# A change to a kernel

A Trainium2 kernel in raw Bass. Each change is traced through the code before it is run; then its result is given, and at the end why.

## The inputs

From the reference program:

~~~python
D_MODEL = 1024
BATCH = 1
SEQ = 256
DEPTH = 2
SSM_GROUP = 16
SSM_GROUPS = 32
SSM_WIDTH = SSM_GROUP * SSM_GROUPS
SSM_STATE = 64
N_HEADS = 8
HEAD_DIM = 64
V_DIM = 2 * HEAD_DIM
QK_WIDTH = N_HEADS * 2 * HEAD_DIM
ATTN_WIDTH = N_HEADS * V_DIM
Q_BLOCK = 128
ROPE_THETA = 10000.0
IN_COLS = SSM_WIDTH + 2 * QK_WIDTH + ATTN_WIDTH + 2 * D_MODEL
SPLITS = [SSM_WIDTH,
          SSM_WIDTH + QK_WIDTH,
          SSM_WIDTH + 2 * QK_WIDTH,
          SSM_WIDTH + 2 * QK_WIDTH + ATTN_WIDTH,
          SSM_WIDTH + 2 * QK_WIDTH + ATTN_WIDTH + D_MODEL]
D_FF = 2816
N_EXPERTS = 8
TOP_K = 2
N_DENSE = (DEPTH + 1) // 2
N_MOE = DEPTH // 2
EPS = 1e-6
SUBLN_EPS = 1e-5
kernel_name = 'hybrid_s5_diffattn_moe_trunk'
~~~

The reference program's inputs, by name, type and shape:

~~~text
x: float32 [1, 256, 1024]
positions: int32 [1, 256]
mix_norm: float32 [2, 1024]
w_in: float32 [2, 1024, 5632]
ssm_lambda_re: float32 [2, 32, 64]
ssm_lambda_im: float32 [2, 32, 64]
ssm_log_dt: float32 [2, 32]
ssm_b_re: float32 [2, 32, 64, 16]
ssm_b_im: float32 [2, 32, 64, 16]
ssm_c_re: float32 [2, 32, 16, 64]
ssm_c_im: float32 [2, 32, 16, 64]
ssm_d: float32 [2, 32, 16]
w_glu: float32 [2, 512, 512]
b_glu: float32 [2, 512]
lambda_q1: float32 [2, 64]
lambda_k1: float32 [2, 64]
lambda_q2: float32 [2, 64]
lambda_k2: float32 [2, 64]
subln: float32 [2, 128]
w_proj_ssm: float32 [2, 512, 1024]
w_proj_attn: float32 [2, 1024, 1024]
w_out: float32 [2, 1024, 1024]
ffn_norm: float32 [2, 1024]
dense_w_gate: float32 [1, 1024, 2816]
dense_w_up: float32 [1, 1024, 2816]
dense_w_down: float32 [1, 2816, 1024]
router_w: float32 [1, 1024, 8]
moe_w_gate: float32 [1, 8, 1024, 2816]
moe_w_up: float32 [1, 8, 1024, 2816]
moe_w_down: float32 [1, 8, 2816, 1024]
final_norm: float32 [1024]
~~~

## The kernel

This version passes the check below. Parts that the changes do not touch are left out, as marked.

~~~python
import math
from contextlib import ExitStack
import numpy as np
import concourse.bass as bass
from concourse import mybir
F32 = mybir.dt.float32
F32R = mybir.dt.float32r
BF16 = mybir.dt.bfloat16
I32 = mybir.dt.int32
U32 = mybir.dt.uint32
ALU = mybir.AluOpType
ACT = mybir.ActivationFunctionType
AX_X = mybir.AxisListType.X
P = 128
SEQ, D, DEPTH = 256, 1024, 2
NT = SEQ // P
KD = D // P
GROUPS, GCH, STATE = 32, 16, 64
PAIRS = GROUPS * STATE // P
SSM_W = GROUPS * GCH
CT = SSM_W // P
CHUNKS = PAIRS // 2
HEADS, HD = 8, 64
SCALE = HD ** -0.5
# ... lines 25 to 44 left out
PAIR_OF = [0, 1, 0, 1, 0, 1, 0, 0, 0, 0, 0, 0, 0, 1, 0, 1, 0, 1]
# ... lines 46 to 57 left out
    return 0.8 - 0.6 * math.exp(-0.3 * l)
FFN_SLOTS = [("g", 0), ("u", 0)]
for _j in range(NJ - 1):
    FFN_SLOTS += [("g", _j + 1), ("u", _j + 1), ("d", _j)]
FFN_SLOTS += [("d", NJ - 1)]
FFN_AT = {what: i for i, what in enumerate(FFN_SLOTS)}
ROUND_SLOTS = [("g", 0), ("u", 0), ("g", 1), ("u", 1)]
for _j in range(NJ - 2):
    ROUND_SLOTS += [("g", _j + 2), ("d", _j), ("u", _j + 2)]
ROUND_SLOTS += [("d", NJ - 2), ("d", NJ - 1)]
ROUND_AT = {what: i for i, what in enumerate(ROUND_SLOTS)}
# ... lines 69 to 74 stand in the diff
            return back
def mixer_mid(s):
    todo = []
    if s in (6, 8, 10, 12):
        todo.append(("qkT", (s - 4) // 2))
    if 0 <= s - 15 < HEADS:
        todo.append(("scores", s - 15))
    if 0 <= s - 16 < HEADS:
        todo.append(("wT", s - 16))
    return todo
def mixer_tail(s):
# ... lines 86 to 90 left out
    if 0 <= s - 2 < PAIRS:
# ... lines 92 to 109 left out
TR_AT = {what: n for n, what in enumerate(TR)}
ROUND_TR = ["ST"] + [f"act{j}" for j in range(NJ - 1)] + ["hs0", f"act{NJ - 1}", "hs1"]
def trunk(nc, t):
    ctx = ExitStack()
    with ctx:
        here = [(nc.sbuf_base + 63) // 64 * 64]
        def at(name, shape, dt, addr):
            return nc.alloc_sbuf_tensor_at(name, list(shape), dt, offset=addr)
# ... lines 118 to 122 left out
        def sb(name, shape, dt=F32):
            a = here[0]
            here[0] += size(shape, dt)
            return at(name, shape, dt, a)
        def room(nbytes):
            a = here[0]
            here[0] += nbytes
            return a
        def sem(name):
            return ctx.enter_context(nc.semaphore(name))
        x = sb("x_tok", [P, NT, D])
        hTh = sb("hT_hi", [P, KD, SEQ], F32R)
        hTl = sb("hT_lo", [P, KD, SEQ], F32R)
        raw = sb("w_raw", [P, NRAW, SLOT])
        wh = sb("w_hi", [P, NW, SLOT], F32R)
        wl = sb("w_lo", [P, NW, SLOT], F32R)
        ident = sb("ident", [P, P])
        identb = sb("identb", [P, P], BF16)
        maskb = sb("maskb", [P, P], BF16)
# ... lines 142 to 151 stand in the diff
        s5c = sb("s5_cos", [P, DEPTH, PAIRS])
        s5s = sb("s5_sin", [P, DEPTH, PAIRS])
        s5fr = sb("s5_fr", [P, DEPTH, PAIRS])
        s5fi = sb("s5_fi", [P, DEPTH, PAIRS])
        stat = sb("norm_stat", [P, 4])
        mean = sb("norm_mean", [P, 4])
        rstd = sb("norm_rstd", [P, 4])
        mx = sb("score_max", [P, 4])
        nb = sb("exp_bias", [P, 4])
        sm = sb("exp_sum", [P, 4])
        rs = sb("exp_rsum", [P, 4])
# ... lines 163 to 178 left out
        uT = at("uT", [P, CT, SEQ], F32, a_u)
        ySh = at("yS_hi", [P, CT, SEQ], F32R, a_yh)
        ySl = at("yS_lo", [P, CT, SEQ], F32R, a_yl)
        tab = at("s5_turns", [P, PAIRS, 2, SEQ], F32, a_tab)
        gs = at("gate_ssm", [P, NT, D], F32, a_tab)
        ga = at("gate_attn", [P, NT, D], F32, a_tab + 8192)
        yBh = at("yB_hi", [P, KD, SEQ], F32R, a_tab + 16384)
        yBl = at("yB_lo", [P, KD, SEQ], F32R, a_tab + 24576)
# ... lines 187 to 189 left out
        tt = at("s5_pool_tmp", [P, 2, SEQ], F32, a_tt)
        t12 = at("s5_dve_tmp", [P, 2, SEQ], F32, a_t12)
        tabt = at("turn_tmp_dve", [P, 8, P], F32, a_rr)
        tabp = at("turn_tmp_pool", [P, 8, P], F32, a_sr)
        gel = at("gelu_tmp", [P, CT, SEQ], F32, a_yl)
        gth = at("gelu_tanh", [P, CT, SEQ], F32, a_yh)
        glt = at("glu_tanh", [P, CT, SEQ], F32, a_rr)
        ropeA = at("rope_a", [P, 512], F32, a_att)
        ropeB = at("rope_b", [P, 512], F32, a_att + 2048)
        ropeC = at("rope_c", [P, 512], F32, a_att + 4096)
        prob = at("prob", [P, 2, 384], F32, a_att)
# ... lines 201 to 208 stand in the diff
        sg = at("silu_g", [P, NT, FB], F32, a_q + 2048)
        aTh = at("actT_hi", [P, 2, SEQ], F32R, a_q + 4096)
        aTl = at("actT_lo", [P, 2, SEQ], F32R, a_q + 6144)
        hsh = at("hsT_hi", [P, KD, P], F32R, a_k)
        hsl = at("hsT_lo", [P, KD, P], F32R, a_k + 4096)
        bTh = at("eactT_hi", [P, 2, 2, P], F32R, a_yl)
        bTl = at("eactT_lo", [P, 2, 2, P], F32R, a_yl + 2048)
        rawx = at("w_raw_more", [P, 1, SLOT], F32, a_tab + 8192)
        whx = [at("w_hi_more0", [P, 1, SLOT], F32R, a_rr), at("w_hi_more1", [P, 1, SLOT], F32R, a_tab + 16384)]
        wlx = [at("w_lo_more0", [P, 1, SLOT], F32R, a_rr + 8192), at("w_lo_more1", [P, 1, SLOT], F32R, a_tab + 24576)]
# ... lines 219 to 228 left out
        rw = rt("router_w", [P, KD, EXPERTS])
# ... lines 230 to 254 left out
        rF = rt("rounds_f", [P, 1])
        rI = rt("rounds", [P, 1], I32)
        iota128 = rt("iota128", [P, P])
        iotai = rt("iota_int", [P, P], I32)
        pcol = rt("place_now", [P, NT])
        gcol = rt("gate_now", [P, NT])
        sp_ = [a_k]
        def su(name, shape, dt=F32):
            a = sp_[0]
            sp_[0] += size(shape, dt)
# ... lines 265 to 281 stand in the diff
        q3 = su("ssm_q3", [P, DEPTH, PAIRS])
        q4 = su("ssm_q4", [P, DEPTH, PAIRS])
        Craw = at("s5_c_raw", [P, 2, PAIRS, GCH], F32, a_att)
        Ctmp = at("s5_c_tmp", [P, 2, PAIRS, GCH], F32, a_att + 2048)
        assert here[0] <= nc.sbuf_usable_end, (here[0], nc.sbuf_usable_end)
        assert mp[0] <= a_tab + 8192 and sp_[0] <= a_k + 8192
        PS = ctx.enter_context(nc.psum_tensor("psum", [P, 8, 512], F32))
        def bank(b):
# ... lines 290 to 299 stand in the diff
        s_tr, s_thi, s_trf = sem("tr_written"), sem("tr_hi_taken"), sem("tr_free")
        s_acc, s_accA, s_accV = sem("acc_written"), sem("acc_taken_act"), sem("acc_taken_dve")
        s_rope = sem("roped")
        s_bu, s_buf, s_scan, s_rot = sem("bu_written"), sem("bu_taken"), sem("scanned"), sem("turned_back")
        s_yc, s_yv = sem("y_products"), sem("y_taken")
        s_gsq, s_gin, s_gth, s_yg, s_ygh, s_ygl = (sem("gelu_square"), sem("gelu_inner"), sem("gelu_tanh_ready"),
                                                   sem("gelu_ready"), sem("yS_hi_ready"), sem("yS_lo_ready"))
        s_sc, s_nb, s_ex, s_w = sem("scores_written"), sem("exp_bias_ready"), sem("exp_ready"), sem("attn_w_ready")
        s_osq, s_ors, s_on = sem("o_squared"), sem("o_rstd_ready"), sem("o_normed")
        s_m = sem("m_ready")
        s_gu, s_sg, s_act = sem("gate_up_written"), sem("silu_ready"), sem("act_ready")
        s_lg, s_route = sem("exp_second_ready"), sem("routed")
        s_M = sem("choices_ready")
        s_S, s_ysb, s_scat, s_scatv = sem("select_ready"), sem("y_copied"), sem("scattered"), sem("scatter_taken")
        s_fin = sem("out_ready")
# ... lines 315 to 318 left out
        def used(seg, i, r=None):
            if seg in (0, 2):
# ... lines 321 to 323 left out
                mine = sum(1 for k in range(i + 1) if slot_block(k)[1] != slot_block(k)[2] - 1)
# ... lines 325 to 329 left out
            mine = sum(1 for k in range(i + 1) if slots[k][0] != "u")
# ... lines 331 to 373 left out
        def split_ahead(split, eng, seg, i):
            if i + AHEAD < SEG:
                split(eng, seg, i + AHEAD)
            elif seg < 2:
                split(eng, seg + 1, i + AHEAD - SEG)
        def parts(seg, i, k):
            return [a.rearrange("p (k n) -> p k n", k=k) for a in split_of(seg, i)]
        def round_split(split, eng, i, r):
            n = i + RAHEAD
            split(eng, 3, n % SEG, r, ahead=n >= SEG)
# ... lines 384 to 386 left out
            def do(self, ins):
                ins.then_inc(self.s, 1)
                self.n += 1
# ... lines 390 to 396 left out
        def _(sp):
            win = t["w_in"].rearrange("l (c p) n -> l p c n", p=P)
            wglu = t["w_glu"].rearrange("l (c p) n -> l p c n", p=P)
            wps = t["w_proj_ssm"].rearrange("l (c p) n -> l p c n", p=P)
            wpa = t["w_proj_attn"].rearrange("l (c p) n -> l p c n", p=P)
            wo = t["w_out"].rearrange("l (c p) n -> l p c n", p=P)
# ... lines 403 to 419 left out
                return (wpa if blk < WO0 else wo)[l, :, half, c:c + 512]
            def load(seg, i, src, r=None, ahead=False):
                if seg < 3:
                    before = seg * SEG + before_in(RAW_POS, i)
                    if before >= 0:
                        sp.wait_ge(s_lo, before + 1)
                elif r is PROLOGUE:
                    sp.wait_ge(s_lo, 3 * SEG + before_in(RAW_POS, i) + 1)
                else:
                    sp.wait_ge(s_lo, nslot(3, before_in(ROUND_POS, i) + (SEG + 1 if ahead else 1), r))
# ... lines 430 to 447 stand in the diff
                        src = ffn_src(t["dense_w_gate"], t["dense_w_up"], t["dense_w_down"], FFN_SLOTS[i], 0)
                    else:
# ... lines 450 to 456 stand in the diff
            moe = (t["moe_w_gate"], t["moe_w_up"], t["moe_w_down"])
            for i in range(RAHEAD):
                load(3, i, ffn_src(*moe, ROUND_SLOTS[i], 0), PROLOGUE)
            sp.wait_ge(s_route, 1)
            rounds = sp.value_load(rI[0:1, 0:1], min_val=EXPERTS, max_val=MAX_ROUNDS)
            with sp.Fori(0, rounds) as r:
                e = sp.value_load(eI[0:1, bass.ds(r, 1)], min_val=0, max_val=EXPERTS - 1)
                for i in range(RAHEAD, SEG):
                    load(3, i, ffn_src(*moe, ROUND_SLOTS[i], e), r)
                e = sp.value_load(eI[0:1, bass.ds(r + 1, 1)], min_val=0, max_val=EXPERTS - 1)
# ... lines 467 to 469 left out
            for q in range(NT):
                sp.wait_ge(s_fin, q + 1)
                sp.dma_start(o[:, q, :], outt[:, q, :]).then_inc(s_out, 16)
            sp.wait_ge(s_out, 16 * NT)
# ... lines 474 to 480 left out
        def double_turns(e, own, p0, w, tmp, n):
            T = tab[:, p0:p0 + 8]
            wr, wi = w[:, :, 0:1].to_broadcast([P, 8, n]), w[:, :, 1:2].to_broadcast([P, 8, n])
# ... lines 484 to 503 left out
        def _(pool):
# ... lines 505 to 514 left out
            nc.gpsimd.tensor_copy(identb[:, :], ident[:, :]).then_inc(s_const, 1)
            def rms_power(n, m, src, dst, k, scale, eps, got, tell):
                pool.wait_ge(got, n)
                own.do(nc.gpsimd.tensor_scalar(m[:, 0:k], src[:, 0:k], scale, eps, ALU.mult, ALU.add))
                own.settle()
                nc.gpsimd.tensor_tensor(dst[:, 0:k], m[:, 0:k], mhalf[:, 0:k], ALU.pow).then_inc(tell, 1)
# ... lines 521 to 549 left out
                        rms_power(HEADS * l + s - 16, oms, oss, ors, 2, 1.0 / P, SUB_EPS, s_osq, s_ors)
                rms_power(2 + 2 * l, mean, stat, rstd, NT, 1.0 / D, EPS, s_ss, s_rstd)
            own.do(nc.gpsimd.memset(below[:, :], 1.0))
            own.do(nc.gpsimd.iota(iotai[:, :], pattern=[[1, P]], base=0, channel_multiplier=0))
            own.settle()
            own.do(nc.gpsimd.memset(ones[:, :], 1.0))
            own.do(nc.gpsimd.tensor_copy(iota128[:, :], iotai[:, :]))
            own.do(nc.gpsimd.tensor_copy(iota8[:, :], iotai[:, 0:8]))
            nc.gpsimd.affine_select(out=below[:, :], in_=below[:, :], compare_op=ALU.is_gt, fill=0.0,
                                    base=0, pattern=[[1, P]], channel_multiplier=-1).then_inc(s_const, 1)
            rms_power(5, mean, stat, rstd, NT, 1.0 / D, EPS, s_ss, s_rstd)
# ... lines 561 to 575 stand in the diff
                    if q == NT - 1:
# ... lines 577 to 583 stand in the diff
            nc.scalar.activation(lame[:, :, :], lams[:, :, :], ACT.Exp).then_inc(s_trig, 1)
            act.wait_ge(s_ang, 2)
            NA = NT * 32
            own.do(nc.scalar.activation(sinT[:, :, :], angr[:, 0:NA].rearrange("p (t f) -> p t f", t=NT), ACT.Sin))
            nc.scalar.activation(s5s[:, :, :], angr[:, NA:].rearrange("p (l q) -> p l q", l=DEPTH), ACT.Sin).then_inc(s_trig, 1)
            own.do(nc.scalar.activation(cosT[:, :, :], angk[:, 0:NA].rearrange("p (t f) -> p t f", t=NT), ACT.Sin))
            nc.scalar.activation(s5c[:, :, :], angk[:, NA:].rearrange("p (l q) -> p l q", l=DEPTH), ACT.Sin).then_inc(s_trig, 1)
            act_split(act, 0, 0)
            act_split(act, 0, 1)
            def norm_hi(l, which):
                for g in range(4):
                    n = TR_AT[l, ("h1", "h2")[which], g]
                    act.wait_ge(s_tr, n + 1)
                    for kk in range(2):
                        k = 2 * g + kk
                        i = nc.scalar.activation(hTh[:, k, :], bank(4 + n % 2)[:, kk * 256:(kk + 1) * 256], ACT.Copy,
                                                 scale=gains[:, which, l, k:k + 1])
                        if kk:
# ... lines 602 to 609 stand in the diff
                    if s == 2:
                        for q in range(2):
                            act.wait_ge(s_acc, 2 * B0 + q + 1)
                            nc.scalar.activation(uT[:, 2 * q:2 * q + 2, :],
                                                 bank(q).rearrange("p (c n) -> p c n", c=2), ACT.Copy).then_inc(s_accA, 1)
                    if s in (12, 14):
                        b = 5 + (s - 12) // 2
                        for q in range(NT):
                            act.wait_ge(s_acc, 2 * (B0 + b) + q + 1)
                            nc.scalar.activation(v[:, q, (b - 5) * 512:(b - 4) * 512],
                                                 bank(2 * PAIR_OF[b] + q), ACT.Copy).then_inc(s_accA, 1)
                    if s in (16, 18, 20, 22):
                        b = 7 + (s - 16) // 2
                        dst = gs if b < 9 else ga
                        if s == 16:
                            act.wait_ge(s_rot, CHUNKS * l + 4)
                        for q in range(NT):
                            act.wait_ge(s_acc, 2 * (B0 + b) + q + 1)
                            nc.scalar.activation(dst[:, q, ((b - 7) % 2) * 512:((b - 7) % 2 + 1) * 512],
                                                 bank(q), ACT.Tanh, scale=0.5).then_inc(s_accA, 1)
                    if 0 <= s - 18 < HEADS:
# ... lines 631 to 634 left out
                        nc.scalar.activation(yBh[:, h, :], bank(4 + n % 2)[:, 0:256], ACT.Copy,
                                             scale=subg[:, l:l + 1]).then_inc(s_thi, 1)
# ... lines 637 to 642 left out
                    kt = (s - 9) // 4 if s in (9, 13, 17, 21) else None
                    if kt is not None:
                        act.wait_ge(s_yv, CT * l + kt + 1)
                        nc.scalar.activation(gel[:, kt, :], uT[:, kt, :], ACT.Square).then_inc(s_gsq, 1)
                    split_ahead(act_split, act, seg, s)
                    if kt is not None:
                        act.wait_ge(s_gin, CT * l + kt + 1)
                        nc.scalar.activation(gth[:, kt, :], gel[:, kt, :], ACT.Tanh, scale=math.sqrt(2 / math.pi)).then_inc(s_gth, 1)
                        act.wait_ge(s_yg, (CT + 1) * l + kt + 1)
                        nc.scalar.activation(ySh[:, kt, :], uT[:, kt, :], ACT.Copy, scale=0.5).then_inc(s_ygh, 1)
                    if s in (6, 8, 10, 12):
                        b = (s - 4) // 2
                        dst = qT if b < 3 else kT
                        for q in range(NT):
# ... lines 657 to 659 left out
                            nc.scalar.activation(dst[:, h0:h0 + 4, q * P:(q + 1) * P],
                                                 bank(4 + n % 2).rearrange("p (h n) -> p h n", h=4), ACT.Copy).then_inc(s_trf, 1)
                    if 0 <= s - 15 < HEADS:
# ... lines 663 to 666 left out
                        for q in range(NT):
                            n, off = (q + 1) * P, q * P
                            for c in range(2):
                                src = bank(2 + c)[:, (1 - q) * 256:(1 - q) * 256 + n]
                                i = nc.scalar.activation(prob[:, c, off:off + n], src, ACT.Exp, scale=SCALE,
# ... lines 672 to 674 left out
                    if s == 23:
                        for c in range(CT):
                            act.wait_ge(s_acc, 2 * (B0 + GLU) + c // 2 + 1)
                            i = nc.scalar.activation(glt[:, c, :], bank(c // 2)[:, (c % 2) * 256:(c % 2 + 1) * 256],
                                                     ACT.Tanh, scale=0.5, bias=bglu[:, l, c:c + 1])
                            if c % 2:
                                i.then_inc(s_accA, 1)
                        act.wait_ge(s_yg, (CT + 1) * (l + 1))
                        nc.scalar.activation(ySh[:, :, :], uT[:, :, :], ACT.Copy, scale=0.25).then_inc(s_ygh, 1)
# ... lines 684 to 692 left out
                if l == 1:
                    act.dma_start(rw[:, :, :], t["router_w"].rearrange("(c p) e -> p c e", p=P)).then_inc(s_rw, 16)
                    act.dma_start(gfin[:, :], t["final_norm"].rearrange("(o d) -> o d", o=1).to_broadcast([P, D])).then_inc(s_gf, 16)
# ... lines 696 to 715 left out
            def hs_hi(b, g):
                for kk in range(4):
                    k = 4 * g + kk
                    i = nc.scalar.activation(hsh[:, k, :], b[:, kk * P:(kk + 1) * P], ACT.Copy,
                                             scale=gains[:, 1, 1, k:k + 1])
# ... lines 721 to 754 left out
                for c in range(2):
                    nc.scalar.activation(ysb[:, c * 512:(c + 1) * 512], bank(c), ACT.Copy).then_inc(s_ysb, 1)
            act.wait_ge(s_xn, 6)
            norm_sums(3)
        @block.vector
        def _(dve):
            own = Own(dve, s_dve)
            V = nc.vector
            def norm(n):
                dve.wait_ge(s_rstd, n)
# ... lines 765 to 776 stand in the diff
            own.do(V.tensor_reduce(lams[:, :, :], lamp[:, :, :, :], AX_X, ALU.add))
            NA = NT * 32
            own.do(V.tensor_copy(posf[:, :], posi[:, :]))
            own.settle()
            for q in range(NT):
                own.do(V.tensor_scalar(ang[:, q * 32:(q + 1) * 32], invf[:, :], posf[:, q:q + 1], None, ALU.mult))
            dve.wait_ge(s_dt, 1)
            own.do(V.tensor_tensor(ang[:, NA:].rearrange("p (l q) -> p l q", l=DEPTH), lim[:, :, :], dtt[:, :, :], ALU.mult))
            V.tensor_tensor(q1[:, :, :], lre[:, :, :], dtt[:, :, :], ALU.mult).then_inc(s_ang, 1)
            own.settle()
# ... lines 787 to 803 left out
            def constants():
# ... lines 805 to 807 left out
                own.do(V.tensor_scalar(bglu[:, :, :], bglu[:, :, :], 0.5, None, ALU.mult))
                own.settle()
                for l in range(DEPTH):
                    own.do(V.tensor_scalar(nlam[:, l:l + 1], nlam[:, l:l + 1], -lam_init(l), None, ALU.add))
                    own.do(V.tensor_scalar(subg[:, l:l + 1], subg[:, l:l + 1], 1.0 - lam_init(l), None, ALU.mult))
# ... lines 813 to 817 left out
                own.do(V.tensor_tensor(f(q3), f(lre), f(lre), ALU.mult))
                own.do(V.tensor_tensor(f(q4), f(lim), f(lim), ALU.mult))
# ... lines 820 to 823 left out
                own.settle()
                own.do(V.tensor_tensor(f(s5fr), f(q1), f(lre), ALU.mult))
                own.do(V.tensor_tensor(f(q4), f(q2), f(lim), ALU.mult))
                own.do(V.tensor_tensor(f(s5fi), f(q2), f(lre), ALU.mult))
                own.do(V.tensor_tensor(f(q3), f(q1), f(lim), ALU.mult))
                own.settle()
                own.do(V.tensor_tensor(f(s5fr), f(s5fr), f(q4), ALU.add))
                own.do(V.tensor_tensor(f(s5fi), f(s5fi), f(q3), ALU.subtract))
                own.settle()
                own.do(V.tensor_tensor(f(s5fr), f(s5fr), f(dtt), ALU.mult))
# ... lines 834 to 840 stand in the diff
                own.do(V.tensor_tensor(Ctmp[:, 1], Craw[:, 1], fi, ALU.mult))
                own.settle()
                for g in range(2):
                    a, b = slice(g * 64, g * 64 + 64), slice(g * 16, g * 16 + 16)
                    own.do(V.tensor_tensor(Cre[a, :, b], Ctmp[a, 0], Ctmp[a, 1], ALU.subtract))
                own.settle()
                own.do(V.tensor_tensor(Ctmp[:, 0], Craw[:, 0], fi, ALU.mult))
                own.do(V.tensor_tensor(Ctmp[:, 1], Craw[:, 1], fr, ALU.mult))
                own.settle()
                own.do(V.tensor_scalar(Ctmp[:, 0], Ctmp[:, 0], -1.0, None, ALU.mult))
# ... lines 851 to 857 left out
            def lo_of(dst, src, hi, scale, last=True):
                i = V.scalar_tensor_tensor(dst, src, scale, hi.bitcast(F32), ALU.mult, ALU.subtract)
                if last:
                    i.then_inc(s_trf, 1)
            def norm_lo(l, which):
                for g in range(4):
# ... lines 864 to 866 left out
                    for kk in range(2):
                        k = 2 * g + kk
                        lo_of(hTl[:, k, :], bank(4 + n % 2)[:, kk * 256:(kk + 1) * 256], hTh[:, k, :],
                              gains[:, which, l, k:k + 1], last=bool(kk))
            def rope(l, b, q):
# ... lines 872 to 875 left out
                src = bank(2 * PAIR_OF[b] + q).rearrange("p (g h f) -> p g h f", g=8, h=2)
# ... lines 877 to 880 left out
                bc3 = lambda a: a.rearrange("p (g f) -> p g f", g=1).to_broadcast([P, 8, 32])
                own.do(V.tensor_tensor(Av[:, :, 0, :], src[:, :, 0, :], bc3(cs), ALU.mult))
                own.do(V.tensor_tensor(Av[:, :, 1, :], src[:, :, 1, :], bc3(cs), ALU.mult))
                own.do(V.tensor_tensor(Bv[:, :, 0, :], src[:, :, 1, :], bc3(ns), ALU.mult))
                V.tensor_tensor(Bv[:, :, 1, :], src[:, :, 0, :], bc3(sn), ALU.mult).then_inc(s_accV, 1)
# ... lines 886 to 891 left out
            def out_block(l, b):
                pair, cs = PAIR_OF[b], slice(block_column(b), block_column(b) + 512)
                for q in range(NT):
                    dve.wait_ge(s_acc, 2 * (BLOCK_COUNT * l + b) + q + 1)
                    src = bank(2 * pair + q)
                    if b < WO0:
                        g_ = gs if b in (PS0, PS0 + 2) else ga
                        i = V.scalar_tensor_tensor(g_[:, q, cs], g_[:, q, cs], 1.0, src, ALU.add, ALU.mult)
                    else:
                        i = V.tensor_tensor(x[:, q, cs], x[:, q, cs], src, ALU.add)
# ... lines 902 to 911 left out
            for l in range(DEPTH):
# ... lines 913 to 915 left out
                for s in range(SEG):
                    kt = (s - 9) // 4 if s in (9, 13, 17, 21) else None
                    if kt is not None:
                        dve.wait_ge(s_yc, CHUNKS * l + 2 * kt + 2)
                        V.scalar_tensor_tensor(uT[:, kt, :], uT[:, kt, :], dskip[:, l, kt:kt + 1],
                                               bank(7)[:, (kt % 2) * 256:(kt % 2 + 1) * 256],
# ... lines 922 to 945 left out
                    if kt is not None:
                        dve.wait_ge(s_gsq, CT * l + kt + 1)
                        own.do(V.tensor_scalar(gel[:, kt, :], gel[:, kt, :], 0.044715, 1.0, ALU.mult, ALU.add))
                        own.settle()
                        V.tensor_tensor(gel[:, kt, :], gel[:, kt, :], uT[:, kt, :], ALU.mult).then_inc(s_gin, 1)
                    if 0 <= s - 18 < HEADS:
# ... lines 952 to 956 left out
                        lo_of(yBl[:, h, :], bank(4 + n % 2)[:, 0:256], yBh[:, h, :], subg[:, l:l + 1])
# ... lines 958 to 964 left out
                    if kt is not None:
                        dve.wait_ge(s_gth, CT * l + kt + 1)
                        V.scalar_tensor_tensor(uT[:, kt, :], gth[:, kt, :], 1.0, uT[:, kt, :],
# ... lines 968 to 982 left out
                    if kt is not None:
                        dve.wait_ge(s_ygh, (CT + 1) * l + kt + 1)
                        V.scalar_tensor_tensor(ySl[:, kt, :], uT[:, kt, :], 0.5, ySh[:, kt, :].bitcast(F32),
# ... lines 986 to 990 left out
                    if 0 <= s - 3 < PAIRS:
                        p = s - 3
                        c, b = p // 2, (p // 2) % 2
                        dve.wait_ge(s_bu, PAIRS * l + p + 1)
# ... lines 995 to 1004 left out
                        dve.wait_ge(s_buf, PAIRS * l + p + 1)
# ... lines 1006 to 1008 left out
                        m = s5m[:, l, p:p + 1].to_broadcast([P, SEQ])
# ... lines 1010 to 1023 left out
                    if s == 23:
                        dve.wait_ge(s_accA, ACCA_L * (l + 1))
                        V.scalar_tensor_tensor(uT[:, :, :].rearrange("p c n -> p (c n)"), glt[:, :, :].rearrange("p c n -> p (c n)"), 1.0,
                                               uT[:, :, :].rearrange("p c n -> p (c n)"), ALU.add, ALU.mult).then_inc(s_yg, 1)
                        dve.wait_ge(s_ygh, (CT + 1) * (l + 1))
                        V.scalar_tensor_tensor(ySl[:, :, :].rearrange("p c n -> p (c n)"), uT[:, :, :].rearrange("p c n -> p (c n)"), 0.25,
# ... lines 1030 to 1095 left out
            dve.wait_ge(s_const, 2)
# ... lines 1097 to 1135 left out
            for k in range(3):
                for src, dst in ([(iota8[:, :], eF[:, 8 + k:9 + k])]
                                 + [(placed[:, q, :], placeR[:, q, 8 + k:9 + k]) for q in range(NT)]
                                 + [(G[:, q, :], gateR[:, q, 8 + k:9 + k]) for q in range(NT)]):
                    own.do(V.tensor_tensor(prod[:, :], ohr[:, k, :], src, ALU.mult))
                    own.settle()
                    own.do(V.tensor_reduce(dst, prod[:, :], AX_X, ALU.add))
# ... lines 1143 to 1160 left out
            def hs_lo(b, g):
                for kk in range(4):
                    k = 4 * g + kk
                    lo_of(hsl[:, k, :], b[:, kk * P:(kk + 1) * P], hsh[:, k, :],
                          gains[:, 1, 1, k:k + 1], last=(kk == 3))
# ... lines 1166 to 1224 left out
        def _(pe):
            mm = nc.tensor.matmul
            def mm3(out, lh, ll, rh, rl, start, stop):
                mm(out, lh, rh, start=start, stop=False)
                mm(out, ll, rh, start=False, stop=False)
                return mm(out, lh, rl, start=False, stop=stop)
# ... lines 1231 to 1238 left out
            def transposes(dst, srcs):
                for k, s in enumerate(srcs):
                    i = nc.tensor.transpose(dst[:, k * P:(k + 1) * P], s, ident[:, :])
                i.then_inc(s_tr, 1)
            def to_T(l, name, src):
                for g in range(4):
                    transposes(tr_bank(TR_AT[l, name, g]),
                               [src[:, q, k * P:(k + 1) * P] for k in (2 * g, 2 * g + 1) for q in range(NT)])
            def between(l, todo):
                for what, h in todo:
                    if what == "scores":
# ... lines 1250 to 1254 left out
                        for c in range(2):
                            for q in (1, 0):
                                n, off = (q + 1) * P, (1 - q) * 256
                                mm(bank(2 + c)[:, off:off + n], qT[c * 64:(c + 1) * 64, h, q * P:(q + 1) * P],
                                   kT[c * 64:(c + 1) * 64, h, 0:n], start=(q == 1), stop=False)
                                i = mm(bank(2 + c)[:, off + q * P:off + n], identb[:, :], maskb[:, :],
# ... lines 1261 to 1266 left out
                    elif what == "o":
# ... lines 1268 to 1272 left out
                        mm(b[:, 0:P], wT[:, 0:P], vh[0], start=True, stop=False)
                        mm(b[:, P:2 * P], wT[:, P:2 * P], vh[0], start=False, stop=False)
                        mm(b[:, P:2 * P], wT[:, 2 * P:3 * P], vh[1], start=False, stop=True).then_inc(s_tr, 1)
                    elif what == "oT":
                        b = tr_bank(TR_AT[l, "oT", h])
                        pe.wait_ge(s_on, HEADS * l + h + 1)
                        transposes(b, [osb[:, q * P:(q + 1) * P] for q in range(NT)])
                    elif what == "qkT":
                        for q in range(NT):
                            b = tr_bank(TR_AT[l, "qkT", 2 * h + q])
                            pe.wait_ge(s_rope, 8 * l + 2 * (h - 1) + q + 1)
                            src = ropeA if q == 0 else ropeC
                            transposes(b, [src[:, k * P:(k + 1) * P] for k in range(4)])
                    elif what == "bu":
# ... lines 1287 to 1298 stand in the diff
                        if h == 0:
                            pe.wait_ge(s_prep, l + 1)
                        if kt >= 2:
                            pe.wait_ge(s_yv, CT * l + kt - 1)
                        for k in range(2):
                            p = 2 * h + k
                            q = p % 4
                            o = PS[32 * q:32 * q + 32, 7, (kt % 2) * 256:(kt % 2 + 1) * 256]
                            mm(o, Cre[:, p, :], sr[:, h % 2, k, :], start=True, stop=False)
                            i = mm(o, Cin[:, p, :], ri[:, h % 2, k, :], start=False, stop=True)
# ... lines 1309 to 1314 left out
            def acc_free(l, b, q=1):
                if b in EVAC_BY_ACT:
                    pe.wait_ge(s_accA, ACCA_L * l + 2 * sum(1 for k in range(b) if k in EVAC_BY_ACT) + q + 1)
                else:
                    pe.wait_ge(s_accV, ACCV_L * l + 2 * sum(1 for k in range(b) if k not in EVAC_BY_ACT) + q + 1)
            pe.wait_ge(s_const, 1)
            for l in range(DEPTH):
# ... lines 1322 to 1325 left out
                for s in range(SEG):
# ... lines 1327 to 1334 left out
                    if blk == GLU:
                        pe.wait_ge(s_ygl, (CT + 1) * l + CT)
                    if blk == PS0:
                        pe.wait_ge(s_ygl, (CT + 1) * (l + 1))
# ... lines 1339 to 1344 left out
                    if blk in (U_BLOCK, GLU):
                        ah, al = (hTh, hTl) if blk == U_BLOCK else (ySh, ySl)
                        for c in range(CT):
# ... lines 1348 to 1359 left out
                            elif h < nh - 1 and c == CT - 1:
# ... lines 1361 to 1383 left out
                if l == 0:
# ... lines 1385 to 1388 left out
                    def gate_up2(j):
                        ig, iu = FFN_AT["g", j], FFN_AT["u", j]
                        for q in range(NT):
# ... lines 1392 to 1396 left out
                            for n, i_ in enumerate((ig, iu)):
                                if q == 0:
                                    pe.wait_ge(s_lo, nslot(1, i_) + 1)
                                H, L = parts(1, i_, KD)
                                for k in range(KD):
                                    i = mm3(bank(6 + q)[:, n * FB:(n + 1) * FB], hTh[:, k, tk], hTl[:, k, tk],
                                            H[:, k, :], L[:, k, :], start=(k == 0 and n == 0), stop=(k == KD - 1 and n == 1))
# ... lines 1404 to 1425 left out
            for q in range(NT):
                for k in range(KD):
                    for n, a in enumerate((hTh, hTl)):
                        i = mm(b[:, q * 8:(q + 1) * 8], a[:, k, q * P:(q + 1) * P].bitcast(F32), rw[:, k, :],
                               start=(q == 0 and k == 0 and n == 0), stop=(q == 1 and k == KD - 1 and n == 1))
# ... lines 1431 to 1433 left out
            mm(b[:, 0:8], below[:, :], M[:, 0, :], start=True, stop=False)
            mm(b[:, 8:16], ones[:, :], M[:, 0, :], start=False, stop=False)
            mm(b[:, 8:16], below[:, :], M[:, 1, :], start=False, stop=False)
            mm(b[:, 16:24], ones[:, :], M[:, 0, :], start=False, stop=False)
            mm(b[:, 16:24], ones[:, :], M[:, 1, :], start=False, stop=True).then_inc(s_tr, 1)
            pe.wait_ge(s_route, 1)
            def gather(b, g):
                for kk in range(4):
                    k = 4 * g + kk
                    for q in range(NT):
                        i = mm(b[:, kk * P:(kk + 1) * P], xn[:, q, k * P:(k + 1) * P], S[:, q, :],
# ... lines 1445 to 1451 left out
            with pe.Fori(0, rounds) as r:
                transposes(tr_bank_r(r, "ST"), [S[:, q, :] for q in range(NT)])
                pe.wait_ge(s_trf, r * R_TR + TR0)
                def up(i):
# ... lines 1456 to 1460 left out
                    H, L = parts(3, i, KD)
                    for k in range(KD):
                        m = mm3(bank(6 + j % 2)[:, n * FB:(n + 1) * FB], hsh[:, k, :], hsl[:, k, :],
                                H[:, k, :], L[:, k, :], start=(k == 0 and n == 0), stop=(k == KD - 1 and n == 1))
# ... lines 1465 to 1488 left out
                        if j == NJ - 1:
                            pe.wait_ge(s_S, r + 2)
                            gather(tr_bank_r(r, "hs0"), 0)
                            turn(j)
                            gather(tr_bank_r(r, "hs1"), 1)
                for q in range(NT):
                    for c in range(2):
                        if q == 0:
                            pe.wait_ge(s_ysb, r * 2 + (c + 1))
                        if q:
# ... lines 1499 to 1527 stand in the diff
    from concourse.bass_utils import run_bass_kernel_spmd
    nc = bacc.Bacc("TRN2", target_bir_lowering=False, num_devices=1)
    arrays, t = {}, {}
    given = {k: np.asarray(v) for k, v in inputs.items()}
    for name, lay in INPUTS.items():
        a = np.ascontiguousarray(lay(given))
        arrays[f"in_{name}"] = a
        t[name] = nc.dram_tensor(f"in_{name}", a.shape, mybir.dt.from_np(a.dtype), kind="ExternalInput").ap()
    t["out"] = nc.dram_tensor("out_trunk", (SEQ, D), F32, kind="ExternalOutput").ap()
    trunk(nc, t)
    r = run_bass_kernel_spmd(nc, [arrays], core_ids=[0])
    return r.results[0]["out_trunk"].reshape(1, SEQ, D)
~~~

## The check

Each version is built for the chip and then run in the instruction-level simulator with its race detector on. The run must end, and the outputs must be finite and agree with the reference within bounds. A version can fail by a data race, a semaphore race, a deadlock, NaN or inf, wrong values, a read of memory that it has not written, or a refusal by the build. The simulator fills memory that was never written with NaN and refuses most reads of bytes that still belong to an earlier tile. The race detector takes semaphore waits and drains, with what follows from them, as order. Queue order serves between TensorE's matmuls and transposes, except in the row-tile case below; on another engine it does not order a compute instruction's write after an earlier compute instruction's read, whatever the distance. It also counts as data races, when nothing orders them, two engines on one PSUM bank and 32-partition quadrant, reads included; two matmuls from different row tiles of one tiling mode into one bank and quadrant; and two Pool instructions in which different Q7 cores both read or both write the same 16 partitions, the cores being counted from each operand's start partition. A wait on an engine's compute instruction covers its earlier compute instructions. Most reads of SBUF or PSUM bytes last written under another tensor's name are refused, padding included.

## Change 1, to the kernel above

~~~diff
--- before.py
+++ after.py
@@ -69,6 +69,17 @@
 NR, RAHEAD = 5, 3
 ROUND_POS = [i % 5 if i < 25 else (i - 25) % 4 for i in range(SEG)]
 ROUND_USES = [ROUND_POS.count(p) for p in range(NR)]
+COLUMN_ARRAYS = [
+    ("norms", 2 * DEPTH * KD, lambda a: np.stack([by_chunk(a["mix_norm"], KD), by_chunk(a["ffn_norm"], KD)], 1)),
+    ("subln", DEPTH, lambda a: a["subln"].transpose(1, 0)),
+    ("b_glu", DEPTH * CT, lambda a: by_chunk(a["b_glu"], CT)),
+    ("ssm_d", DEPTH * CT, lambda a: by_chunk(a["ssm_d"], CT)),
+    ("lam_re", DEPTH * PAIRS, lambda a: by_chunk(a["ssm_lambda_re"], PAIRS)),
+    ("lam_im", DEPTH * PAIRS, lambda a: by_chunk(a["ssm_lambda_im"], PAIRS)),
+    ("log_dt", DEPTH * PAIRS, lambda a: np.repeat(a["ssm_log_dt"].reshape(DEPTH, PAIRS, 2).transpose(2, 0, 1), STATE, 0)),
+]
+COL_AT = {n: sum(k for _, k, _ in COLUMN_ARRAYS[:i]) for i, (n, _, _) in enumerate(COLUMN_ARRAYS)}
+COLUMNS = sum(k for _, k, _ in COLUMN_ARRAYS)
 def before_in(pos, i):
     for back in range(i - 1, i - 1 - SEG, -1):
         if pos[back % SEG] == pos[i]:
@@ -142,10 +153,15 @@
         cosT = sb("rope_cos", [P, NT, 32])
         sinT = sb("rope_sin", [P, NT, 32])
         nsinT = sb("rope_nsin", [P, NT, 32])
-        gains = sb("gains", [P, 2, DEPTH, KD])
-        subg = sb("subln_gain", [P, DEPTH])
-        bglu = sb("half_b_glu", [P, DEPTH, CT])
-        dskip = sb("ssm_d", [P, DEPTH, CT])
+        a_cols = here[0]
+        cols = sb("columns", [P, COLUMNS])
+        gains = at("gains", [P, 2, DEPTH, KD], F32, a_cols)
+        subg = at("subln_gain", [P, DEPTH], F32, a_cols + 4 * COL_AT["subln"])
+        bglu = at("half_b_glu", [P, DEPTH, CT], F32, a_cols + 4 * COL_AT["b_glu"])
+        dskip = at("ssm_d", [P, DEPTH, CT], F32, a_cols + 4 * COL_AT["ssm_d"])
+        lre = at("ssm_lre", [P, DEPTH, PAIRS], F32, a_cols + 4 * COL_AT["lam_re"])
+        lim = at("ssm_lim", [P, DEPTH, PAIRS], F32, a_cols + 4 * COL_AT["lam_im"])
+        ldt = at("ssm_ldt", [P, DEPTH, PAIRS], F32, a_cols + 4 * COL_AT["log_dt"])
         nlam = sb("minus_lambda", [P, DEPTH])
         mhalf = sb("minus_half", [P, 4])
         s5m = sb("s5_mag", [P, DEPTH, PAIRS])
@@ -201,8 +217,7 @@
         wT = at("attn_wT", [P, 384], F32, a_att + 3072)
         osq = sb("o_square_out", [P, 256])
         osb = at("o_tok", [P, 256], F32, a_att + 4608)
-        Bre = sb("s5_b_re", [P, CT, P])
-        Bim = sb("s5_b_im", [P, CT, P])
+        Bst = sb("s5_b", [P, 2, CT, P])
         Cre = sb("s5_c_re", [P, PAIRS, 32])
         Cin = sb("s5_c_nim", [P, PAIRS, 32])
         act_t = at("act_tok", [P, NT, FB], F32, a_q)
@@ -265,17 +280,16 @@
             return at(name, shape, dt, a)
         posi = su("positions_int", [P, NT], I32)
         posf = su("positions_f", [P, NT])
-        invf = su("inv_freq", [P, 32])
         ang = su("angle", [P, NT * 32 + DEPTH * PAIRS])
         angk = su("angle_turns", [P, NT * 32 + DEPTH * PAIRS])
         angr = su("angle_rest", [P, NT * 32 + DEPTH * PAIRS])
-        lamv = su("lambda_vecs", [P, 4, DEPTH, HD])
+        a_rows = sp_[0]
+        rows_ = su("rows", [P, 4 * DEPTH * HD + HD // 2])
+        lamv = at("lambda_vecs", [P, 4, DEPTH, HD], F32, a_rows)
+        invf = at("inv_freq", [P, HD // 2], F32, a_rows + 4 * 4 * DEPTH * HD)
         lamp = su("lambda_prod", [P, 2, DEPTH, HD])
         lams = su("lambda_sum", [P, 2, DEPTH])
         lame = su("lambda_exp", [P, 2, DEPTH])
-        lre = su("ssm_lre", [P, DEPTH, PAIRS])
-        lim = su("ssm_lim", [P, DEPTH, PAIRS])
-        ldt = su("ssm_ldt", [P, DEPTH, PAIRS])
         dtt = su("ssm_dt", [P, DEPTH, PAIRS])
         q1 = su("ssm_q1", [P, DEPTH, PAIRS])
         q2 = su("ssm_q2", [P, DEPTH, PAIRS])
@@ -290,10 +304,10 @@
             return PS[:, b, :]
         s_raw = [sem(f"raw_landed{p}") for p in range(NR)]
         s_hi, s_lo, s_used = sem("w_hi_ready"), sem("w_lo_ready"), sem("w_used")
-        s_x0, s_set, s_s5l, s_c, s_b = sem("x_landed"), sem("setup_landed"), sem("s5_landed"), sem("c_landed"), sem("b_landed")
+        s_x0, s_set, s_cols, s_c, s_b = sem("x_landed"), sem("rows_landed"), sem("columns_landed"), sem("c_landed"), sem("b_landed")
         s_gf, s_rw, s_out = sem("final_gain_landed"), sem("router_landed"), sem("out_stored")
         s_pool, s_dve, s_actc = sem("pool_step"), sem("dve_step"), sem("act_step")
-        s_const, s_bz = sem("constants_ready"), sem("b_zeroed")
+        s_const = sem("constants_ready")
         s_ang, s_trig, s_dt = sem("angles_ready"), sem("trig_ready"), sem("dt_ready")
         s_tabp, s_prep = sem("turns_by_pool"), sem("c_scaled")
         s_ss, s_rstd, s_xn = sem("norm_sum"), sem("norm_rstd_ready"), sem("x_normed_ready")
@@ -430,18 +444,9 @@
                 k = src.shape[1]
                 sp.dma_start(raw_of(seg, i).rearrange("p (k n) -> p k n", k=k), src).then_inc(landed(seg, i, 0)[0], 16)
             sp.dma_start(x[:, :, :], t["x"].rearrange("(t p) d -> p t d", p=P)).then_inc(s_x0, 16)
-            sp.dma_start(lre[:, :, :], t["lam_re"]).then_inc(s_s5l, 16)
-            sp.dma_start(lim[:, :, :], t["lam_im"]).then_inc(s_s5l, 16)
-            for g in range(2):
-                sp.dma_start(ldt[g * 64:(g + 1) * 64, :, :],
-                             t["log_dt"][g:g + 1].to_broadcast([64, DEPTH, PAIRS])).then_inc(s_s5l, 16)
             def load_s5(l):
-                for dst, name in ((Bre, "b_re"), (Bim, "b_im")):
-                    for g in range(8):
-                        src = t[name][l].rearrange("(k c) s -> c k s", k=CT)[16 * g:16 * g + 16]
-                        sp.dma_start(dst[16 * g:16 * g + 16, :, (g % 2) * 64:(g % 2) * 64 + 64], src).then_inc(s_b, 16)
-                sp.dma_start(Craw[:, 0], t["c_re"][l]).then_inc(s_c, 16)
-                sp.dma_start(Craw[:, 1], t["c_im"][l]).then_inc(s_c, 16)
+                sp.dma_start(Bst[:, :, :, :], t["s5_b"][l]).then_inc(s_b, 16)
+                sp.dma_start(Craw[:, :, :, :], t["s5_c"][l]).then_inc(s_c, 16)
             for seg in range(3):
                 for i in range(SEG):
                     if seg == 1:
@@ -450,7 +455,6 @@
                         src = mixer_src(seg // 2, i)
                     load(seg, i, src)
                     if (seg, i) == (0, 1):
-                        sp.wait_ge(s_bz, 1)
                         load_s5(0)
                     if (seg, i) == (1, 4):
                         load_s5(1)
@@ -561,15 +565,9 @@
         @block.scalar
         def _(act):
             own = Own(act, s_actc)
-            act.dma_start(gains[:, 0], t["mix_norm"]).then_inc(s_set, 16)
-            act.dma_start(gains[:, 1], t["ffn_norm"]).then_inc(s_set, 16)
-            act.dma_start(subg[:, :], t["subln"]).then_inc(s_set, 16)
-            act.dma_start(bglu[:, :, :], t["b_glu"]).then_inc(s_set, 16)
-            act.dma_start(dskip[:, :, :], t["ssm_d"]).then_inc(s_set, 16)
+            act.dma_start(cols[:, :], t["columns"]).then_inc(s_cols, 16)
+            act.dma_start(rows_[:, :], t["rows"].to_broadcast([P, 4 * DEPTH * HD + HD // 2])).then_inc(s_set, 16)
             act.dma_start(posi[:, :], t["positions"]).then_inc(s_set, 16)
-            act.dma_start(invf[:, :], t["inv_freq"].rearrange("(o f) -> o f", o=1).to_broadcast([P, 32])).then_inc(s_set, 16)
-            for n, name in enumerate(("lambda_q1", "lambda_k1", "lambda_q2", "lambda_k2")):
-                act.dma_start(lamv[:, n], t[name].rearrange("(o l) d -> o l d", o=1).to_broadcast([P, DEPTH, HD])).then_inc(s_set, 16)
             def norm_sums(n):
                 for q in range(NT):
                     i = nc.scalar.activation(outsq[:, q, :], x[:, q, :], ACT.Square, accum_out=stat[:, q:q + 1])
@@ -577,7 +575,7 @@
                         i.then_inc(s_ss, 1)
             act.wait_ge(s_x0, 16)
             norm_sums(0)
-            act.wait_ge(s_s5l, 64)
+            act.wait_ge(s_cols, 16)
             nc.scalar.activation(dtt[:, :, :], ldt[:, :, :], ACT.Exp).then_inc(s_dt, 1)
             act.wait_ge(s_ang, 1)
             own.do(nc.scalar.activation(s5m[:, :, :], q1[:, :, :], ACT.Exp))
@@ -602,8 +600,6 @@
                             i.then_inc(s_thi, 1)
             for l in range(DEPTH):
                 seg = 2 * l
-                if l == 0:
-                    act.wait_ge(s_set, 16 * 11)
                 norm_hi(l, 0)
                 B0 = BLOCK_COUNT * l
                 for s in range(SEG):
@@ -765,12 +761,10 @@
                 for q in range(NT):
                     i = V.tensor_scalar(xn[:, q, :], x[:, q, :], rstd[:, q:q + 1], None, ALU.mult)
                 i.then_inc(s_xn, 1)
-            own.do(V.memset(Bre[:, :, :], 0.0))
             own.do(V.memset(Cre[:, :, :], 0.0))
             own.do(V.memset(Cin[:, :, :], 0.0))
-            V.memset(Bim[:, :, :], 0.0).then_inc(s_bz, 1)
             norm(1)
-            dve.wait_ge(s_set, 16 * 11)
+            dve.wait_ge(s_set, 32)
             own.do(V.tensor_tensor(lamp[:, 0], lamv[:, 0], lamv[:, 1], ALU.mult))
             own.do(V.tensor_tensor(lamp[:, 1], lamv[:, 2], lamv[:, 3], ALU.mult))
             own.settle()
@@ -834,7 +828,7 @@
                 own.do(V.tensor_tensor(f(s5fi), f(s5fi), f(dtt), ALU.mult))
                 own.settle()
             def scale_c(l):
-                dve.wait_ge(s_c, 32 * (l + 1))
+                dve.wait_ge(s_c, 16 * (l + 1))
                 fr = s5fr[:, l, :].rearrange("p (q o) -> p q o", o=1).to_broadcast([P, PAIRS, GCH])
                 fi = s5fi[:, l, :].rearrange("p (q o) -> p q o", o=1).to_broadcast([P, PAIRS, GCH])
                 own.do(V.tensor_tensor(Ctmp[:, 0], Craw[:, 0], fr, ALU.mult))
@@ -1287,12 +1281,12 @@
                         kt, q = h // 4, h % 4
                         if h == 0:
                             pe.wait_ge(s_accA, ACCA_L * l + 2)
-                            pe.wait_ge(s_b, 256 * (l + 1))
+                            pe.wait_ge(s_b, 16 * (l + 1))
                         if h or l:
                             pe.wait_ge(s_buf, PAIRS * l + h)
                         rows = slice(32 * q, 32 * q + 32)
-                        mm(bank(6)[:, 0:256], Bre[rows, kt, :], uT[rows, kt, :], start=True, stop=False)
-                        mm(bank(6)[:, 256:512], Bim[rows, kt, :], uT[rows, kt, :], start=False, stop=True).then_inc(s_bu, 1)
+                        mm(bank(6)[:, 0:256], Bst[rows, 0, kt, :], uT[rows, kt, :], start=True, stop=False)
+                        mm(bank(6)[:, 256:512], Bst[rows, 1, kt, :], uT[rows, kt, :], start=False, stop=True).then_inc(s_bu, 1)
                     elif what == "y":
                         pe.wait_ge(s_rot, CHUNKS * l + h + 1)
                         kt = h // 2
@@ -1499,29 +1493,31 @@
                             pe.wait_ge(s_scatv, r * 4 + (c + 1))
                         mm(bank(2 + c), ST[:, q * P:(q + 1) * P], ysb[:, c * 512:(c + 1) * 512],
                            start=True, stop=True).then_inc(s_scat, 1)
+def by_chunk(a, n):
+    return a.reshape(DEPTH, n, P).transpose(2, 0, 1)
+def inv_freq():
+    return (10000.0 ** (-np.arange(0, HD, 2, dtype=np.float32) / HD)).astype(np.float32).reshape(1, -1)
+def wide_b(b):
+    w = np.zeros((DEPTH, P, CT, P), b.dtype)
+    v = b.transpose(0, 1, 3, 2).reshape(DEPTH, CT, P // GCH, GCH, STATE)
+    for g in range(P // GCH):
+        w[:, g * GCH:(g + 1) * GCH, :, (g % 2) * STATE:(g % 2 + 1) * STATE] = v[:, :, g].transpose(0, 2, 1, 3)
+    return w
 INPUTS = {
     "x": lambda a: a["x"].reshape(SEQ, D),
     "positions": lambda a: a["positions"].reshape(NT, P).transpose(1, 0),
-    "mix_norm": lambda a: a["mix_norm"].reshape(DEPTH, KD, P).transpose(2, 0, 1),
-    "ffn_norm": lambda a: a["ffn_norm"].reshape(DEPTH, KD, P).transpose(2, 0, 1),
-    "subln": lambda a: a["subln"].transpose(1, 0),
-    "b_glu": lambda a: a["b_glu"].reshape(DEPTH, CT, P).transpose(2, 0, 1),
-    "ssm_d": lambda a: a["ssm_d"].reshape(DEPTH, CT, P).transpose(2, 0, 1),
-    "lam_re": lambda a: a["ssm_lambda_re"].reshape(DEPTH, PAIRS, P).transpose(2, 0, 1),
-    "lam_im": lambda a: a["ssm_lambda_im"].reshape(DEPTH, PAIRS, P).transpose(2, 0, 1),
-    "log_dt": lambda a: a["ssm_log_dt"].reshape(DEPTH, PAIRS, 2).transpose(2, 0, 1),
-    "b_re": lambda a: a["ssm_b_re"].transpose(0, 1, 3, 2).reshape(DEPTH, SSM_W, STATE),
-    "b_im": lambda a: a["ssm_b_im"].transpose(0, 1, 3, 2).reshape(DEPTH, SSM_W, STATE),
-    "c_re": lambda a: a["ssm_c_re"].reshape(DEPTH, PAIRS, 2, GCH, STATE).transpose(0, 2, 4, 1, 3).reshape(DEPTH, P, PAIRS, GCH),
-    "c_im": lambda a: a["ssm_c_im"].reshape(DEPTH, PAIRS, 2, GCH, STATE).transpose(0, 2, 4, 1, 3).reshape(DEPTH, P, PAIRS, GCH),
-    "inv_freq": lambda a: (10000.0 ** (-np.arange(0, HD, 2, dtype=np.float32) / HD)).astype(np.float32),
+    "columns": lambda a: np.concatenate([lay(a).reshape(P, -1) for _, _, lay in COLUMN_ARRAYS], 1),
+    "rows": lambda a: np.concatenate([a["lambda_q1"].reshape(1, -1), a["lambda_k1"].reshape(1, -1),
+                                      a["lambda_q2"].reshape(1, -1), a["lambda_k2"].reshape(1, -1), inv_freq()], 1),
+    "s5_b": lambda a: np.stack([wide_b(a["ssm_b_re"]), wide_b(a["ssm_b_im"])], 2),
+    "s5_c": lambda a: np.stack([a[n].reshape(DEPTH, PAIRS, 2, GCH, STATE).transpose(0, 2, 4, 1, 3)
+                                .reshape(DEPTH, P, PAIRS, GCH) for n in ("ssm_c_re", "ssm_c_im")], 2),
     "router_w": lambda a: a["router_w"].reshape(D, EXPERTS),
     "moe_w_gate": lambda a: a["moe_w_gate"].reshape(EXPERTS, D, FF),
     "moe_w_up": lambda a: a["moe_w_up"].reshape(EXPERTS, D, FF),
     "moe_w_down": lambda a: a["moe_w_down"].reshape(EXPERTS, FF, D),
 }
-for _n in ("w_in", "w_glu", "w_proj_ssm", "w_proj_attn", "w_out", "lambda_q1", "lambda_k1", "lambda_q2", "lambda_k2",
-           "dense_w_gate", "dense_w_up", "dense_w_down", "final_norm"):
+for _n in ("w_in", "w_glu", "w_proj_ssm", "w_proj_attn", "w_out", "dense_w_gate", "dense_w_up", "dense_w_down", "final_norm"):
     INPUTS[_n] = (lambda n: lambda a: a[n])(_n)
 def kernel(**inputs):
     import concourse.bacc as bacc
~~~

### Trace

1. Hunks in order.
- `COLUMN_ARRAYS`, `COL_AT`, `COLUMNS`: host-side layout and offsets.
- `cols` is a new tensor, and `gains`, `subg`, `bglu`, `dskip`, `lre`, `lim`, `ldt` become separate `at(...)` tensors over its bytes.
- `Bre`/`Bim` become `Bst` [P, 2, CT, P].
- `rows_` is new in the setup area, with `lamv` and `invf` over it; the old `lre`, `lim`, `ldt` leave that area.
- Semaphores: `s_s5l` becomes `s_cols`, `s_bz` goes.
- SP: the `lre`/`lim`/`ldt` loads go; `load_s5` is two DMAs; the wait on `s_bz` goes.
- ACT: three DMAs replace eleven; `act.wait_ge(s_cols, 16)` replaces 64 on `s_s5l`; the wait of 16 * 11 on `s_set` goes.
- DVE: memsets of `Bre`, `Bim` go; `s_set` 32; `s_c` 16 * (l + 1).
- PE: `s_b` 16 * (l + 1), operands from `Bst`.
- Host: `by_chunk`, `inv_freq`, `wide_b`, `INPUTS`.

2. Column layout. Widths are norms 2*2*8 = 32, subln 2, b_glu 8, ssm_d 8, and lam_re, lam_im, log_dt 2*16 = 32 each, in all 146. `COL_AT` gives 0, 32, 34, 42, 50, 82, 114. `by_chunk` yields [128, 2, n]; stacking the norms on axis 1 yields [128, 2, 2, 8], which is the `gains` layout. For log_dt, [2, 2, 16] repeated 64 times on axis 0 yields 128 rows, with g=0 on 0..63, as the two removed DMAs placed it. The last alias starts at byte 456 and ends at 584 = 4*146. Every offset is a multiple of 4, so values and alignment agree. The lambdas name `by_chunk` before its definition, but are called only in `kernel`.

3. Row layout. Four arrays of 2*64 make 512, plus 32 frequencies, in all 544 = `4 * DEPTH * HD + HD // 2`. `invf` begins at byte 2048. The source is (1, 544) broadcast to [128, 544]; a repeating DMA source is allowed. Shapes agree.

4. Does `Bst` hold zeros where the memset used to put them? `wide_b` starts from `np.zeros` [2, 128, 4, 128] and fills rows 16g..16g+15 at columns (g % 2)*64. For g=0 columns 0..63, for g=3 columns 64..127, for g=7 rows 112..127 and columns 64..127: the same blocks as the removed SP loop. The stack on axis 2 makes `t["s5_b"][l]` [128, 2, 4, 128], matching the destination, and one DMA covers the whole tensor. So the `s_bz` pair has no remaining purpose; its only printed wait and increment are both gone. `s5_c` [l] is [128, 2, 16, 16], matching `Craw`.

5. Semaphore counts. Each layer has one DMA on `s_b` and one on `s_c`, so 16 then 32 match `16 * (l + 1)`. Can layer 1's increments meet layer 0's wait? `load_s5(1)` is issued at (1, 4) behind a wait on `s_lo`, and the former 256 and 32 counts depended on the same position. The layer 0 DMA is issued at (0, 1), long before, and the slot waits up to (1, 4) depend on weight slots whose use follows segment 0's matmuls. The exact lines of `used` are left out, but the placement is unchanged and `Craw`/B were overwritten there already. `s_set` has two DMAs, rows and positions: 32 is the full total of both. `s_cols` has one DMA and a wait of 16.

6. Does each reader of the column bytes come after the DMA? ACT waits on `s_cols` before its first use, so `norm_hi` at l=0, which reads `gains`, follows on the same engine without the removed wait. DVE reads `lim` and `lre` after `dve.wait_ge(s_dt, 1)`, and `s_dt` is incremented by the ACT instruction behind the `s_cols` wait. Later DVE reads of `gains`, `bglu`, `subg`, `dskip` are behind that wait. In time, the order holds.

7. Under which name were those bytes written? The first printed writer is `act.dma_start(cols[:, :], t["columns"]).then_inc(s_cols, 16)`: the tensor named "columns". The first reader is `nc.scalar.activation(dtt[:, :, :], ldt[:, :, :], ACT.Exp)`. `ldt` is `at("ssm_ldt", ...)`, made by `nc.alloc_sbuf_tensor_at` as a tensor of its own at `a_cols + 456`; it is not a slice or rearrangement of `cols`. No instruction writes under "ssm_ldt" any more, since the SP DMAs into `ldt` are removed. The check refuses most reads of bytes last written under another tensor's name, and these 128 bytes per partition were last written as "columns". Order by `s_cols` does not alter the name. The read is met on every schedule.

8. The same question for the rows. The DMA writes `rows_` ("rows"); DVE then reads `lamv[:, 0]` ("lambda_vecs") in the `lamp` product and `invf` ("inv_freq") in the angle product. Neither has a writer under its own name. `gains`, `lre`, `lim` and `dskip` repeat the fault, and the in-place scalings of `bglu` and `subg` read before they write.

9. Is that habit already in the printed kernel? Overlays such as `gel` over `yS_lo`, `prob` over `rope_a` and `gs` over `s5_turns` are each written under their own name before being read: `gel` by the Square, `prob` by the Exp, `gs` by the Tanh. `PS` is one tensor with sliced banks, and `.bitcast(F32)` on `hTh` keeps the tensor. No printed line reads an overlay that only another name wrote, so nothing there shows such a read to be accepted.

10. PE operands: `Bst[rows, 0, kt, :]` is [32, 128] starting at partition 32q, and `uT[rows, kt, :]` starts there too; F32 both, with free step 1. The outputs are halves of bank 6 as before, from one row tile per h. Legal.

11. Space. B is 2*2048 bytes before and 4096 after. The main area gains the 384 bytes of `lre`, `lim`, `ldt`, subject to `size` rounding, which is left out; the setup area shrinks by about as much. The growth is small and the total cannot be formed.

12. Weighing. Layout, counts, order and operand legality hold. The fault met first is the ACT read of `ldt` (or DVE's read of `lamv`, depending on timing), both reads of bytes written under another name and both certain. Forecast: the simulator will refuse the read in the setup, before any mixer block.

Verdict before the run: it reads memory that it has not written, or goes out of bounds (chance of passing: 7 in 100).

### Result

The version was refused by the build.

~~~text
AssertionError: SBUF tensor half_b_glu_64 offset=124936 not aligned to 32
  line 1533, in kernel: trunk(nc, t)
  line 160, in trunk: bglu = at("half_b_glu", [P, DEPTH, CT], F32, a_cols + 4 * COL_AT["b_glu"])
  line 128, in at: return nc.alloc_sbuf_tensor_at(name, list(shape), dt, offset=addr)
~~~

## Trying a fix

The build stops in `at`, where `half_b_glu_64` at offset 124936 is not a multiple of 32. `COL_AT["b_glu"]` is 32 + 2 = 34, so `bglu` starts 136 bytes past `a_cols`, which puts `a_cols` at 124800, a multiple of 32. `gains` and `subg`, at 0 and 128, passed; 136 leaves 8. `dskip`, `lre`, `lim` and `ldt`, at 168, 200, 328 and 456, break the rule as well. Step 2 tested multiples of 4 only. Padding the columns would not suffice: as step 7 found, the DMA writes "columns" while the readers name other tensors, and step 8 finds the same for `lamv` and `invf`. A repair has to supply views of the written tensors, which need no placement and keep the writer's name.

~~~diff
--- before.py
+++ after.py
@@ -154,13 +154,12 @@
         sinT = sb("rope_sin", [P, NT, 32])
         nsinT = sb("rope_nsin", [P, NT, 32])
-        a_cols = here[0]
         cols = sb("columns", [P, COLUMNS])
-        gains = at("gains", [P, 2, DEPTH, KD], F32, a_cols)
-        subg = at("subln_gain", [P, DEPTH], F32, a_cols + 4 * COL_AT["subln"])
-        bglu = at("half_b_glu", [P, DEPTH, CT], F32, a_cols + 4 * COL_AT["b_glu"])
-        dskip = at("ssm_d", [P, DEPTH, CT], F32, a_cols + 4 * COL_AT["ssm_d"])
-        lre = at("ssm_lre", [P, DEPTH, PAIRS], F32, a_cols + 4 * COL_AT["lam_re"])
-        lim = at("ssm_lim", [P, DEPTH, PAIRS], F32, a_cols + 4 * COL_AT["lam_im"])
-        ldt = at("ssm_ldt", [P, DEPTH, PAIRS], F32, a_cols + 4 * COL_AT["log_dt"])
+        gains = cols[:, 0:COL_AT["subln"]].rearrange("p (w l k) -> p w l k", w=2, l=DEPTH)
+        subg = cols[:, COL_AT["subln"]:COL_AT["b_glu"]]
+        bglu = cols[:, COL_AT["b_glu"]:COL_AT["ssm_d"]].rearrange("p (l c) -> p l c", l=DEPTH)
+        dskip = cols[:, COL_AT["ssm_d"]:COL_AT["lam_re"]].rearrange("p (l c) -> p l c", l=DEPTH)
+        lre = cols[:, COL_AT["lam_re"]:COL_AT["lam_im"]].rearrange("p (l q) -> p l q", l=DEPTH)
+        lim = cols[:, COL_AT["lam_im"]:COL_AT["log_dt"]].rearrange("p (l q) -> p l q", l=DEPTH)
+        ldt = cols[:, COL_AT["log_dt"]:COLUMNS].rearrange("p (l q) -> p l q", l=DEPTH)
         nlam = sb("minus_lambda", [P, DEPTH])
         mhalf = sb("minus_half", [P, 4])
@@ -284,8 +283,7 @@
         angk = su("angle_turns", [P, NT * 32 + DEPTH * PAIRS])
         angr = su("angle_rest", [P, NT * 32 + DEPTH * PAIRS])
-        a_rows = sp_[0]
         rows_ = su("rows", [P, 4 * DEPTH * HD + HD // 2])
-        lamv = at("lambda_vecs", [P, 4, DEPTH, HD], F32, a_rows)
-        invf = at("inv_freq", [P, HD // 2], F32, a_rows + 4 * 4 * DEPTH * HD)
+        lamv = rows_[:, 0:4 * DEPTH * HD].rearrange("p (n l d) -> p n l d", n=4, l=DEPTH)
+        invf = rows_[:, 4 * DEPTH * HD:4 * DEPTH * HD + HD // 2]
         lamp = su("lambda_prod", [P, 2, DEPTH, HD])
         lams = su("lambda_sum", [P, 2, DEPTH])
~~~

No tensor is placed at an odd column offset any more, and every read of the columns and rows names the tensor that its DMA wrote. The views keep the old shapes, so the printed uses index them unchanged. The remaining risks are the left-out helper `f`, which likely rearranges its argument and has to accept a view, and the SBUF total, which grows by a few hundred bytes. Both seem small, so a pass is likely. Chance of passing: 83 in 100.

The patched version passed the check.

The pass confirms that the slices meet the build and the check; the patched version was not run on a chip. The patch cures the fault and keeps the packed DMAs. "A repair has to supply views" is too strong: separate DMAs into aligned tensors would also do. The refusal by name was not run, and the `rows_` hunk, where `invf` at byte 2048 kept its base's alignment, was not tested alone. The forecast guessed at the left-out `f`.

## Why change 1 failed

The builder's message states the rule: a tensor placed by `nc.alloc_sbuf_tensor_at`, as it is called here, must start at a multiple of 32 bytes. Before the change `sb` or `su` placed each of these arrays as a tensor of its own, advancing by `size`, which likely rounds. A slice has no placement; the 4-byte element alignment that the Trainium skill's SBUF page gives for operands remains, and every column meets it.

On a chip. The build refuses this version, so no program exists and nothing reaches a chip.

The trace in hindsight. Step 2 went wrong: "Every offset is a multiple of 4, so values and alignment agree." It took the operand rule for element size as the builder's rule for placing a tensor and never tested 32. Its own offsets showed the fault: shifts of 128 for `subg` and 136 for `bglu` cannot both be multiples of 32 from any start. Step 12 then carried its result forward and predicted a simulator refusal, which a refused build never reaches.

Steps 7 and 8 name a second fault: bytes written as "columns" or "rows" and read under another name. The check's wording supports it, but no run showed it, since the build stopped first. The patched version does not have it, because the names are slices of `cols` and `rows_`. The field layout in step 2, 146 columns in 584 bytes, recounts correctly.

To carry over. When a change packs several small arrays and places named tensors inside them with `nc.alloc_sbuf_tensor_at`, reduce each start, base plus byte offset, modulo 32, as well as checking element alignment. A two-column fp32 field shifts everything behind it by 8 bytes.
